# A change to a kernel

A Trainium2 kernel in Tile. Each change is traced through the code before it is run; then its result is given, and at the end why.

## The inputs

From the reference program:

~~~python
D_MODEL = 1024
BATCH = 1
SEQ = 512
DEPTH = 2
CHUNK = 64
RET_HEADS = 4
RET_DK = 128
RET_DV = 256
RET_QK = RET_HEADS * RET_DK
RET_V = RET_HEADS * RET_DV
ROPE_BASE = 10000.0
HG_HEADS = 8
HG_DK = 128
HG_DV = 128
HG_K = HG_HEADS * HG_DK
HG_V = HG_HEADS * HG_DV
HG_BLOCK = 16
SWA_HQ = 16
SWA_HKV = 4
SWA_HD = 64
SWA_Q = SWA_HQ * SWA_HD
SWA_KV = SWA_HKV * SWA_HD
SWA_WINDOW = 128
SWA_WIN_CHUNKS = SWA_WINDOW // CHUNK
D_FF = 2816
N_EXPERTS = 8
TOP_K = 2
D_EXP = 3584
N_DENSE = (DEPTH + 1) // 2
N_MOE = DEPTH // 2
LN_EPS = 1e-5
RMS_EPS = 1e-6
DN_ALPHA = (2.0 * DEPTH) ** 0.25
DN_BETA = (8.0 * DEPTH) ** -0.25
IN_SPLITS = (RET_QK, RET_QK, RET_V, RET_V,
             HG_K, HG_K, HG_V, HG_V,
             SWA_Q, SWA_KV, SWA_KV,
             D_MODEL, D_MODEL, D_MODEL)
N_IN = sum(IN_SPLITS)
kernel_name = "hybrid_retention_hgrn2_swa_moe_deepnorm"
_drawn_inputs = setup_inputs
def setup_inputs(seed: int = 0) -> dict:
    key = jax.random.key(seed)
    ks = jax.random.split(key, 24)
    f32 = jnp.float32
    D = D_MODEL
    def nrm(k, shape, scale):
        return jax.random.normal(k, shape, f32) * scale
    return {
        'x': nrm(ks[0], (BATCH, SEQ, D), 1.0),
        'ln_in_g': 1.0 + nrm(ks[1], (D,), 0.02),
        'ln_in_b': nrm(ks[2], (D,), 0.02),
        'w_in': nrm(ks[3], (DEPTH, D, N_IN), D ** -0.5),
        'ret_w_out': nrm(ks[4], (DEPTH, RET_V, D), DN_BETA * RET_V ** -0.5),
        'hgrn_lower_bounds': 1.0 + nrm(ks[5], (DEPTH, HG_K), 0.5),
        'hgrn_norm_g': 1.0 + nrm(ks[6], (DEPTH, HG_DV), 0.02),
        'hgrn_w_out': nrm(ks[7], (DEPTH, HG_V, D), DN_BETA * HG_V ** -0.5),
        'swa_sinks': nrm(ks[8], (DEPTH, SWA_HQ), 0.5),
        'swa_w_out': nrm(ks[9], (DEPTH, SWA_Q, D), DN_BETA * SWA_Q ** -0.5),
        'w_o': nrm(ks[10], (DEPTH, D, D), DN_BETA * D ** -0.5),
        'ln_mix_g': 1.0 + nrm(ks[11], (DEPTH, D), 0.02),
        'ln_mix_b': nrm(ks[12], (DEPTH, D), 0.02),
        'ffn_w_gate': nrm(ks[13], (N_DENSE, D, D_FF), D ** -0.5),
        'ffn_w_up': nrm(ks[14], (N_DENSE, D, D_FF), D ** -0.5),
        'ffn_w_down': nrm(ks[15], (N_DENSE, D_FF, D), DN_BETA * D_FF ** -0.5),
        'moe_router': nrm(ks[16], (N_MOE, D, N_EXPERTS), D ** -0.5),
        'moe_w_gate': nrm(ks[17], (N_MOE, N_EXPERTS, D, D_EXP), D ** -0.5),
        'moe_w_up': nrm(ks[18], (N_MOE, N_EXPERTS, D, D_EXP), D ** -0.5),
        'moe_w_down': nrm(ks[19], (N_MOE, N_EXPERTS, D_EXP, D), DN_BETA * D_EXP ** -0.5),
        'ln_ffn_g': 1.0 + nrm(ks[20], (DEPTH, D), 0.02),
        'ln_ffn_b': nrm(ks[21], (DEPTH, D), 0.02),
    }
def setup_inputs(seed=0):
    import zlib
    import numpy as np
    out = dict(_drawn_inputs(seed))
    spreads = {}
    factors = {'hgrn_norm_g': 8.0, 'swa_sinks': 8.0}
    for name, (base, spread) in spreads.items():
        noise = np.random.default_rng([zlib.crc32(name.encode()), seed]).standard_normal(out[name].shape)
        drawn = base * np.exp(spread * noise) if base else spread * noise
        out[name] = __import__('jax').numpy.asarray(drawn.astype(out[name].dtype))
    for name, factor in factors.items():
        out[name] = (out[name] * factor).astype(out[name].dtype)
    return out
~~~

## The kernel

This version passes the check below. Parts that the changes do not touch are left out, as marked.

~~~python
import math
from contextlib import ExitStack
import numpy as np
import concourse.bass as bass
import concourse.tile as tile
from concourse import mybir
F32 = mybir.dt.float32
FR = mybir.dt.float32r
BF = mybir.dt.bfloat16
F16 = mybir.dt.float16
I32 = mybir.dt.int32
U8 = mybir.dt.uint8
# ... lines 13 to 15 left out
PSUM = bass.MemoryType.PSUM
DRAM = bass.MemoryType.DRAM
P = 128
D = 1024
S = 512
NJ = S // P
KD = D // P
DEPTH = 2
RH, RDK, RDV = 4, 128, 256
HH = 8
HQ, HKV, HD = 16, 4, 64
GQ = HQ // HKV
DFF = 2816
KF = DFF // P
NE = 8
DEXP = 3584
KE = DEXP // P
LN_EPS = 1e-5
RMS_EPS = 1e-6
ALPHA = (2.0 * DEPTH) ** 0.25
# ... lines 36 to 41 stand in the diff
OFF = np.concatenate([[0], np.cumsum(SPLITS)]).tolist()
RQ, RK, RV, RG, HGQ, HGF, HGI, HGG, SQ, SK, SV, GA, GB, GC = range(14)
def swa_heads():
    return [(gp, i, par) for gp in range(HKV // 2) for i in range(GQ) for par in range(2)]
def col_chunk(w, cols):
    k = w.shape[0] // P
    return w[:, cols].reshape(k, P, len(cols)).transpose(1, 0, 2).reshape(P, -1)
def wide_chunks(w, cols, per):
    k = w.shape[0] // P
    t = w[:, cols].reshape(k // per, per, P, len(cols)).transpose(0, 2, 1, 3)
    return [t[i].reshape(P, -1) for i in range(k // per)]
def r_(a, n):
    return list(range(a, a + n))
def layer_stream(w_in, ret, hg, swa, w_o):
    def cols(part, a, n=128):
        return col_chunk(w_in, r_(OFF[part] + a, n))
    def wide(part, a):
        return wide_chunks(w_in, r_(OFF[part] + a, 512), 2)
    def gated(gate, wy):
        g = [cols(gate, 128 * d) for d in range(KD)]
        y = [col_chunk(wy, r_(128 * d, 128)) for d in range(KD)]
        o = g[:GATE_AHEAD]
        for d in range(KD):
            o.append(y[d])
            o += g[d + GATE_AHEAD:d + GATE_AHEAD + 1]
        return o
    def head(h):
        return [cols(HGF, 128 * h), cols(HGQ, 128 * h)]
    def ret_head(h):
        return [cols(RQ, 128 * h), cols(RK, 128 * h)]
    rows = []
    for gp, i, par in swa_heads():
        rows += r_(64 * ((2 * gp + par) * GQ + i), 64)
    out = wide(HGI, 0)
# ... lines 76 to 83 stand in the diff
    out += gated(GB, hg)
    out += gated(GA, ret)
    for half in range(2):
        out += wide_chunks(w_o, r_(512 * half, 512), 2)
    return np.ascontiguousarray(np.stack(out))
def ffn_stream(wg, wu, wd):
    out = []
    for f in range(KF):
        out.append(col_chunk(wg, r_(128 * f, 128)))
        out.append(col_chunk(wu, r_(128 * f, 128)))
    for half in range(2):
        out += wide_chunks(wd, r_(512 * half, 512), 2)
    return np.ascontiguousarray(np.stack(out))
def moe_gu(wg, wu):
    a = wg.reshape(NE, KD, P, KE, P)
    b = wu.reshape(NE, KD, P, KE, P)
    t = np.stack([a, b], 0)
    return np.ascontiguousarray(t.transpose(1, 4, 0, 3, 2, 5)).reshape(NE, KE, 2, P, KD * P)
def moe_down(wd):
    t = wd.reshape(NE, 4, 7, P, KD, P)
    return np.ascontiguousarray(t.transpose(0, 4, 1, 3, 2, 5)).reshape(NE, KD, 4, P, 7 * P)
def constants():
    c = {}
    c["ident"] = np.eye(P, dtype=np.float32)
    half = RDK // 2
    inv = (1.0 / (np.float32(10000.0) ** np.linspace(0.0, 1.0, half, dtype=np.float32))).astype(np.float32)
    ang = np.arange(S, dtype=np.float32)[None, :] * inv[:, None]
    cs, sn = np.cos(ang).astype(np.float32), np.sin(ang).astype(np.float32)
    c["rot"] = np.stack([np.concatenate([cs, cs], 0), np.concatenate([-sn, sn], 0)], 1)
    t = np.arange(S)[None, :] - np.arange(P)[:, None]
    dec = []
    for h in range(RH):
        lg = math.log(1.0 - 2.0 ** (-5.0 - h))
        dec.append(np.where(t >= 0, np.exp(np.maximum(t, 0) * lg) * RDK ** -0.5, 0.0))
    c["decay"] = np.ascontiguousarray(np.stack(dec, 1)).astype(np.float32)
# ... lines 119 to 126 left out
    c["iota"] = np.ascontiguousarray(np.broadcast_to(np.arange(CAP, dtype=np.float32)[None, :], (P, CAP)))
    e = np.arange(NE, dtype=np.float32)
# ... lines 129 to 132 left out
    c["tok"] = tk
    return c
class Stream:
    def __init__(self, nc, pool, ahead, raws, parts, half):
        self.nc, self.pool, self.ahead, self.raws, self.parts, self.half = nc, pool, ahead, raws, parts, half
# ... lines 138 to 140 left out
    def _prep(self):
        nc = self.nc
        ap = self.todo.pop(0)
        n = ap.shape[-1]
        raw = self.pool.tile([P, 1024], F32, name="raw", bufs=self.raws)
        nc.sync.dma_start(raw[:, :n], ap)
        hi = self.pool.tile([P, 1024], FR, name="whi", bufs=self.parts)
        lo = self.pool.tile([P, 1024], F16 if self.half else FR, name="wlo", bufs=self.parts)
        if self.half:
            nc.scalar.activation(hi[:, :n], raw[:, :n], AF.Copy, scale=WS)
            nc.vector.scalar_tensor_tensor(lo[:, :n], raw[:, :n], WS, hi[:, :n].bitcast(F32),
                                           op0=OP.mult, op1=OP.subtract)
        else:
            nc.scalar.activation(hi[:, :n], raw[:, :n], AF.Copy)
            nc.vector.tensor_tensor(lo[:, :n], raw[:, :n], hi[:, :n].bitcast(F32), OP.subtract)
        self.ready.append((hi, lo))
    def fill(self, n=None):
        while self.todo and len(self.ready) < (n or self.ahead):
            self._prep()
    def take(self, n=1):
        self.fill(n)
        r = [self.ready.pop(0) for _ in range(n)]
# ... lines 163 to 166 left out
def body(tc, A, out, dbg=None):
    nc = tc.nc
    es = ExitStack()
    const = es.enter_context(tc.tile_pool(name="const", bufs=1))
    es_h = ExitStack()
    spool = es_h.enter_context(tc.tile_pool(name="stream", bufs=1))
    hpool = es_h.enter_context(tc.tile_pool(name="hT", bufs=1))
    psM = es.enter_context(tc.tile_pool(name="psM", bufs=4, space=PSUM))
# ... lines 175 to 181 stand in the diff
    def load_const(name, shape, dt=F32):
        t = const.tile(shape, dt, name=name)
        G.dma_start(t, A[name])
# ... lines 185 to 190 stand in the diff
    V.memset(eps_ln, LN_EPS)
    eps_rms = const.tile([P, 1], F32, name="eps_rms")
    V.memset(eps_rms, RMS_EPS)
    zero1 = const.tile([P, 1], F32, name="zero1")
    V.memset(zero1, 0.0)
    def split_evac(ps, hi, lo, src_f32=None):
        SC.activation(hi, ps, AF.Copy)
        V.tensor_tensor(lo, ps, hi.bitcast(F32), OP.subtract)
    def mm3(ps, whi, wlo, xhi, xlo, first, last):
        T.matmul(ps, whi, xhi, start=first, stop=False)
        T.matmul(ps, whi, xlo, start=False, stop=False)
        T.matmul(ps, wlo, xhi, start=False, stop=last)
    hbuf = []
    def ln_tile(pool, j, r, gb, bb, hT, to_out):
        st = pool.tile([P, 2, 6], F32, name="ln_st", bufs=2)
        for q in range(2):
            V.bn_stats(st[:, q], r[:, 512 * q:512 * q + 512])
        mv = pool.tile([P, 4], F32, name="ln_mv", bufs=2)
        V.bn_aggr(mv[:, 0:2], st)
# ... lines 210 to 213 left out
        if to_out is not None:
            SY.dma_start(to_out[j * P:(j + 1) * P], r)
            return
        SC.dma_start(hbuf[0][j * P:(j + 1) * P], r)
        for kk in range(2):
            tp = psM.tile([P, 4, P], F32, name="mx")
            for k in range(4):
                T.transpose(tp[:, k], r[:, (4 * kk + k) * P:(4 * kk + k + 1) * P], ident)
            split_evac(tp, hT[0][:, 4 * kk:4 * kk + 4, j * P:(j + 1) * P],
                       hT[1][:, 4 * kk:4 * kk + 4, j * P:(j + 1) * P])
    def new_hT():
        hi = hpool.tile([P, KD, S], FR, name="hThi")
        lo = hpool.tile([P, KD, S], FR, name="hTlo")
        return hi, lo
    def new_hbuf(n):
        hb = dram.tile([S, D], F32, name=f"hspill{n}")
        hbuf[:] = [hb]
    def proj_f(hT, kn=KD):
        whi, wlo = stream.next()
        ps = psA.tile([P, S], F32, name="acc")
# ... lines 234 to 239 stand in the diff
        pss = []
        for i in range(n):
            ps = psA.tile([P, S], F32, name="acc")
            pss.append(ps)
        for th in range(2):
            tk = slice(256 * th, 256 * th + 256)
            for ps, (whi, wlo) in zip(pss, ws):
                for k in range(KD):
                    sl = slice(k * P, (k + 1) * P)
                    mm3(ps[:, tk], whi[:, sl], wlo[:, sl], hT[0][:, k, tk], hT[1][:, k, tk], k == 0, k == KD - 1)
        return pss
    def proj_t(xT, kn, per, n):
        pss = []
        for j in range(NJ):
            ps = psA.tile([P, n], F32, name="acc")
            pss.append(ps)
        def tile_(j, k, w, q):
            tj = slice(j * P, (j + 1) * P)
            sl = slice(q * n, (q + 1) * n)
            T.matmul(pss[j], xT[0][:, k, tj], w[0][:, sl], start=(k == 0), stop=False)
            T.matmul(pss[j], xT[0][:, k, tj], w[1][:, sl], start=False, stop=False)
            T.matmul(pss[j], xT[1][:, k, tj], w[0][:, sl], start=False, stop=(k == kn - 1))
        nch = kn // per
        last = min(4, nch)
        for c in range(nch - last):
            w = stream.next()
# ... lines 266 to 276 stand in the diff
        SC.dma_start(gb, rows(g_ap))
        bb = pool.tile([P, D], F32, name="ln_b", bufs=1)
        SC.dma_start(bb, rows(b_ap))
        old = hbuf[0]
        rs = []
        for j in range(NJ):
            r = pool.tile([P, D], F32, name="ln_r", bufs=4)
            SC.dma_start(r, old[j * P:(j + 1) * P])
            rs.append(r)
        new_hbuf(nxt)
        for half in range(2):
            pss = proj_t(xT, kn, per, 512)
            for j in range(NJ):
                sl = slice(512 * half, 512 * half + 512)
                V.scalar_tensor_tensor(rs[j][:, sl], rs[j][:, sl], ALPHA, pss[j], op0=OP.mult, op1=OP.add)
        hT = new_hT()
        for j in range(NJ):
            ln_tile(pool, j, rs[j], gb, bb, hT, None)
            if after is not None:
                after(j, hT)
        return hT
    def add_stream(name, n):
        stream.add([A[name][i] for i in range(n)])
    add_stream("w_l0", A["w_l0"].shape[0])
    add_stream("w_ffn", A["w_ffn"].shape[0])
    add_stream("w_l1", A["w_l1"].shape[0])
    hT = new_hT()
    new_hbuf("in")
    with tc.tile_pool(name="ln0", bufs=1) as pool:
        rs = []
        for j in range(NJ):
            r = pool.tile([P, D], F32, name="ln_r", bufs=4)
            SY.dma_start(r, A["x"][j * P:(j + 1) * P])
            rs.append(r)
            if j == 0:
                gb = pool.tile([P, D], F32, name="ln_g", bufs=1)
                SY.dma_start(gb, rows(A["ln_in_g"]))
                bb = pool.tile([P, D], F32, name="ln_b", bufs=1)
                SY.dma_start(bb, rows(A["ln_in_b"]))
# ... lines 316 to 319 left out
    with tc.tile_pool(name="cm", bufs=1) as pool:
        cm = pool.tile([P, NJ, P], F32, name="cm")
        G.dma_start(cm, A["cmask"])
# ... lines 323 to 325 left out
    G.dma_start(hng, A["hgrn_norm_g"].rearrange("l d -> (l d)")[None, :].broadcast_to([P, DEPTH * P])
                .rearrange("p (l d) -> p l d", l=DEPTH))
    sinks = const.tile([P, DEPTH, 2, 2, GQ], F32, name="sinks")
    G.dma_start(sinks.rearrange("p l a b i -> p (l a b i)"), rows(A["sinks"]))
    lbt = const.tile([P, DEPTH, HH], F32, name="lbt")
    G.dma_start(lbt, A["lower"])
    lbs = const.tile([P, 6, HH], F32, name="lbs")
    ad = []
    for i in range(2):
        t = const.tile([P, NJ, P], F32, name=f"adiag{i}")
        V.memset(t, 0.0)
        ad.append(t)
# ... lines 338 to 349 left out
    rt = const.tile([P, KD, 2, NE], FR, name="rt")
    tri = const.tile([P, P], BF, name="tri")
    tok = const.tile([P, NJ, 2], BF, name="tokb")
    with tc.tile_pool(name="rtr", bufs=1) as pool:
        raw = pool.tile([P, KD, NE], F32, name="rraw")
        G.dma_start(raw, A["router"])
        SC.activation(rt[:, :, 0], raw, AF.Copy)
        V.tensor_tensor(rt[:, :, 1], raw, rt[:, :, 0].bitcast(F32), OP.subtract)
        tri32 = pool.tile([P, P], F32, name="tri32")
        G.dma_start(tri32, A["tri"])
        V.tensor_copy(tri, tri32)
        tok32 = pool.tile([P, NJ, 2], F32, name="tok32")
        G.dma_start(tok32, A["tok"])
        V.tensor_copy(tok, tok32)
# ... lines 364 to 367 left out
    def gated_norm(pool, o_j, n, gate_j, width):
        ss = pool.tile([P, 2, NJ], F32, name="ss", bufs=2)
        scr = pool.tile([P, width], F32, name="scr", bufs=1)
        for j in range(n):
            SC.activation(scr, o_j[j], AF.Square, accum_out=ss[:, 0, j:j + 1])
        SC.activation(ss[:, 1, :n], ss[:, 0, :n], AF.Sqrt, bias=eps_rms, scale=1.0 / width)
        V.reciprocal(ss[:, 1, :n], ss[:, 1, :n])
        for j in range(n):
            V.scalar_tensor_tensor(gate_j[j], o_j[j], ss[:, 1, j:j + 1], gate_j[j], op0=OP.mult, op1=OP.mult)
    def to_branch(gate, c0, br, k):
        tp = psM.tile([P, NJ, P], F32, name="mx")
        for j in range(NJ):
# ... lines 380 to 387 stand in the diff
    def ret_qk(pool, hT, rot):
        qk = []
        for which in range(2):
            ps = proj_f(hT)
            sw = pool.tile([P, S], F32, name="sw", bufs=2)
            SC.activation(sw[0:64], ps[64:128], AF.Copy)
            SC.activation(sw[64:128], ps[0:64], AF.Copy)
            t = pool.tile([P, S], F32, name="rqk", bufs=4)
            V.tensor_tensor(t, ps, rot[:, 0], OP.mult)
            G.tensor_tensor(sw, sw, rot[:, 1], OP.mult)
            G.tensor_tensor(t, t, sw, OP.add)
            qk.append(t)
        return qk
    def ret_head(pool, h, qk, v, g, decay):
        hh = h % 2
        q, k = qk
        pt = []
        for i in range(NJ):
            n = S - i * P
            ps = psM.tile([P, S], F32, name="mx")
            T.matmul(ps[:, :n], k[:, i * P:(i + 1) * P], q[:, i * P:], start=True, stop=True)
# ... lines 409 to 423 stand in the diff
        k = pool.tile([P, S], F32, name="hk", bufs=2)
        SC.activation(f, ps, AF.Sigmoid)
        SC.activation(k, ps, AF.Sigmoid, scale=-1.0)
        if layer > 0:
            V.tensor_scalar(f, f, lbs[:, 4, h:h + 1], lbs[:, 3, h:h + 1], op0=OP.mult, op1=OP.add)
            V.tensor_scalar(k, k, lbs[:, 4, h:h + 1], None, op0=OP.mult)
        ps = proj_f(hT)
        q = pool.tile([P, S], F32, name="hq", bufs=3)
# ... lines 432 to 438 stand in the diff
            return t.rearrange("p (b two h) -> p b two h", two=2, h=hw)
        def double(hw):
            nb = S // (2 * hw)
            cv, ev = bl(c, hw), bl(e, hw)
            G.tensor_tensor(ev[:, :, 0], ev[:, :, 0],
                            cv[:, :, 1, hw - 1:hw].broadcast_to([P, nb, hw]), OP.mult)
# ... lines 445 to 447 left out
        SC.activation(e1[:, :, 0], c1[:, :, 1], AF.Copy)
        G.memset(e1[:, :, 1], 1.0)
# ... lines 450 to 457 left out
        qd = pool.tile([P, S], F32, name="hqd", bufs=2)
        kd = pool.tile([P, S], F32, name="hkd", bufs=2)
        qdv, kdv = bl(qd, 16), bl(kd, 16)
        V.tensor_tensor(qdv[:, :, 0], qv[:, :, 0], rv[:, :, 0], OP.mult)
        V.tensor_tensor(qdv[:, :, 1], qv[:, :, 1], cv[:, :, 1], OP.mult)
        G.tensor_tensor(kdv[:, :, 0], kv[:, :, 0], ev[:, :, 0], OP.mult)
        V.tensor_tensor(kdv[:, :, 1], kv[:, :, 1], rv[:, :, 1], OP.mult)
        ql, kl = {}, {}
        for hw in (32, 64, 128, 256):
            double(hw // 2)
            nb = S // (2 * hw)
            ql[hw] = pool.tile([P, nb, hw], F32, name=f"ql{hw}", bufs=2)
# ... lines 470 to 475 stand in the diff
            T.matmul(pd[:, j], kd[:, j * P:(j + 1) * P], qd[:, j * P:(j + 1) * P], start=True, stop=True)
        V.copy_predicated(a, cmask, pd)
        pl = psM.tile([P, 2, NJ, 64], F32, name="mx")
        for j in range(NJ):
            T.matmul(pl[0:64, 0, j], kl[32][:, 2 * j:2 * j + 2].rearrange("p a b -> p (a b)"),
                     ql[32][:, 2 * j:2 * j + 2].rearrange("p a b -> p (a b)"), start=True, stop=True)
            T.matmul(pl[0:64, 1, j], kl[64][:, j], ql[64][:, j], start=True, stop=True)
        SC.activation(a[0:32, :, 32:64], pl[0:32, 0, :, 0:32], AF.Copy)
        SC.activation(a[64:96, :, 96:128], pl[32:64, 0, :, 32:64], AF.Copy)
        SC.activation(a[0:64, :, 64:128], pl[0:64, 1], AF.Copy)
        px = psM.tile([P, 2, 256], F32, name="mx")
        for i in range(2):
            T.matmul(px[:, i], kl[256][:, 0, i * P:(i + 1) * P], ql[256][:, 0], start=True, stop=True)
        ax = pool.tile([P, 2, 256], F32, name="ax", bufs=1)
        SC.activation(ax, px, AF.Copy)
        py = psM.tile([P, 2, P], F32, name="mx")
        for i in range(2):
# ... lines 493 to 498 stand in the diff
            if j % 2:
                terms.append((ay[:, j // 2], j - 1))
            if j >= 2:
                terms += [(ax[:, i, (j - 2) * P:(j - 1) * P], i) for i in range(2)]
# ... lines 503 to 539 stand in the diff
        khi, klo = [], []
        lo_, hi_ = slice(0, 64), slice(64, 128)
        for c in range(2):
            ps = proj_f(hT)
            for rp in (lo_, hi_):
                kh = pool.tile([P, S], FR, name="skh", bufs=4)
                kl = pool.tile([P, S], FR, name="skl", bufs=4)
                for dst in (lo_, hi_):
                    SC.activation(kh[dst], ps[rp], AF.Copy)
                for dst in (lo_, hi_):
                    V.tensor_tensor(kl[dst], ps[rp], kh[rp].bitcast(F32), OP.subtract)
                khi.append(kh)
                klo.append(kl)
        v = pool.tile([P, NJ, 256], F32, name="sv", bufs=1)
        for j, ps in enumerate(proj_t(hT, KD, 4, 256)):
            SC.activation(v[:, j], ps, AF.Copy)
# ... lines 556 to 562 stand in the diff
                for i2 in range(2):
                    qj = q[:, 2 * ii + i2, j * P:(j + 1) * P]
                    T.matmul(ps[:, i2, w0:], qj, khi[g][:, kw], start=True, stop=False)
# ... lines 566 to 572 stand in the diff
            V.tensor_scalar(st[:, 1], st[:, 0], -1.0, None, op0=OP.mult)
            V.tensor_tensor(st[:, 2], sk, st[:, 0], OP.subtract)
            SC.activation(st[:, 2], st[:, 2], AF.Exp)
            for i in range(GQ):
                SC.activation(s[:, i, w0:], s[:, i, w0:], AF.Exp, bias=st[:, 1, i:i + 1], scale=HD ** -0.5,
                              accum_out=st[:, 3, i:i + 1])
            V.tensor_tensor(st[:, 3], st[:, 3], st[:, 2], OP.add)
# ... lines 580 to 603 stand in the diff
                ps = proj_f(hT)
                for i, own, oth in ((2 * a, lo_, hi_), (2 * a + 1, hi_, lo_)):
# ... lines 606 to 625 stand in the diff
            if first:
                V.tensor_tensor(mg[d], ps, sg, OP.mult)
            else:
                V.tensor_tensor(sg, ps, sg, OP.mult)
                if fin is None:
                    G.tensor_tensor(mg[d], mg[d], sg, OP.add)
                else:
                    G.tensor_tensor(sg, mg[d], sg, OP.add)
                    SC.activation(fin[0][:, d], sg, AF.Copy)
                    V.tensor_tensor(fin[1][:, d], sg, fin[0][:, d].bitcast(F32), OP.subtract)
            if d + GATE_AHEAD < KD:
                gate()
    def pair(pool, name):
        hi = pool.tile([P, KD, S], FR, name=name + "hi", bufs=1)
        lo = pool.tile([P, KD, S], FR, name=name + "lo", bufs=1)
        return hi, lo
    def mixers(layer, hT, g_ap, b_ap, after=None):
        def pool_(name, side=None, waits="tile"):
            es_ = ExitStack()
            return es_, es_.enter_context(tc.tile_pool(name=name, bufs=1, reuse_waits=waits, side=side))
        e_bp, bp = pool_("mixb")
        e_tok, tok = pool_("tok", "right")
        v0 = token_major(tok, "tokv", hT, AF.Copy)
# ... lines 649 to 658 stand in the diff
        for d in range(KD):
# ... lines 660 to 685 stand in the diff
        e_ln, pool = pool_("lnp")
# ... lines 687 to 692 stand in the diff
            hi = pool.tile([P, KF, S], FR, name="hidhi")
            lo = pool.tile([P, KF, S], FR, name="hidlo")
            with tc.tile_pool(name="lnf", bufs=1, reuse_waits="tile") as lp:
                first = proj_f_halves(hT, 4)
                for f in range(KF):
                    pg = first.pop(0) if first else proj_f(hT)
                    t = lp.tile([P, S], F32, name="fg", bufs=2)
                    SC.activation(t, pg, AF.Silu)
                    pu = first.pop(0) if first else proj_f(hT)
                    V.tensor_tensor(t, pu, t, OP.mult)
                    SC.activation(hi[:, f], t, AF.Copy)
                    V.tensor_tensor(lo[:, f], t, hi[:, f].bitcast(F32), OP.subtract)
                return out_ln(lp, (hi, lo), KF, 2, g_ap, b_ap, "f")
    def overflow(pool, e, hT, ovd, acc):
        ow = pool.tile([P, NJ], F32, name="ow")
        SY.dma_start(ow, ovd[bass.ds(e, 1)].rearrange("o p j -> (o p) j"))
        def weight(ap, n):
            raw = pool.tile([P, 1024], F32, name="oraw")
            SY.dma_start(raw[:, :n], ap.rearrange("o p c -> (o p) c"))
            hi = pool.tile([P, 1024], FR, name="ohi")
            SC.activation(hi[:, :n], raw[:, :n], AF.Copy)
            lo = pool.tile([P, 1024], FR, name="olo")
            V.tensor_tensor(lo[:, :n], raw[:, :n], hi[:, :n].bitcast(F32), OP.subtract)
            return hi, lo
        half = KE // 4
        for part in range(4):
            hhi = pool.tile([P, half, S], FR, name="ohhi")
            hlo = pool.tile([P, half, S], FR, name="ohlo")
            for f in range(half):
                pss = []
                for q in range(2):
                    hi, lo = weight(A["w_gu"][bass.ds(e, 1), half * part + f, q], KD * P)
                    ps = psA.tile([P, S], F32, name="acc")
                    for k in range(KD):
                        sl = slice(k * P, (k + 1) * P)
                        mm3(ps, hi[:, sl], lo[:, sl], hT[0][:, k], hT[1][:, k], k == 0, k == KD - 1)
                    pss.append(ps)
                t = pool.tile([P, S], F32, name="ot")
                SC.activation(t, pss[0], AF.Silu)
                V.tensor_tensor(t, pss[1], t, OP.mult)
                SC.activation(hhi[:, f], t, AF.Copy)
                V.tensor_tensor(hlo[:, f], t, hhi[:, f].bitcast(F32), OP.subtract)
            for d in range(KD):
                ps = psA.tile([P, S], F32, name="acc")
                hi, lo = weight(A["w_dn"][bass.ds(e, 1), d, part], half * P)
                for f in range(half):
                    sl = slice(f * P, (f + 1) * P)
                    mm3(ps, hi[:, sl], lo[:, sl], hhi[:, f], hlo[:, f], f == 0, f == half - 1)
                t = pool.tile([P, S], F32, name="ot")
                SC.activation(t, ps, AF.Copy)
                tp = psM.tile([P, NJ, P], F32, name="mx")
                for j in range(NJ):
                    T.transpose(tp[:, j], t[:, j * P:(j + 1) * P], ident)
# ... lines 746 to 749 left out
    def route(j, hT):
        if j == 0:
            t = psM.tile([P, NJ, NE], F32, name="mx")
            route_ps.append(t)
        pl = route_ps[0][:, j]
        tj = slice(j * P, (j + 1) * P)
        for k in range(KD):
            mm3(pl, hT[0][:, k, tj], hT[1][:, k, tj], rt[:, k, 0], rt[:, k, 1], k == 0, k == KD - 1)
    def moe(hT, g_ap, b_ap):
        with tc.tile_pool(name="route", bufs=1, side="right") as mp, ExitStack() as psg_:
# ... lines 760 to 762 left out
            SC.activation(lg, route_ps[0], AF.Copy)
            dump("logits", lg)
# ... lines 765 to 783 left out
            pr = psM.tile([P, NJ, NE], F32, name="mx")
            for j in range(NJ):
                for i in range(j + 1):
                    T.matmul(pr[:, j], tri if i == j else ones, selb[:, i], start=(i == 0), stop=(i == j))
            rank = mp.tile([P, NJ, NE], F32, name="rank")
            SC.activation(rank, pr, AF.Copy)
            def gather(e):
                xg = mp.tile([P, KD, 2, CAP], FR, name="xg", bufs=2)
                xh = mp.tile([P, KD, CAP], F16, name="xh", bufs=2)
# ... lines 793 to 796 left out
                for b0, bn in blocks:
                    pi = psM.tile([P, 2], F32, name="mx")
                    for j in range(NJ):
                        T.matmul(pi[:bn], o1[:, j, b0:b0 + bn], tok[:, j], start=(j == 0), stop=(j == NJ - 1))
# ... lines 801 to 805 left out
                    G.indirect_dma_start(out=xt[:bn], out_offset=None, in_=hsrc[:, :],
                                         in_offset=bass.IndirectOffsetOnAxis(ap=ix[:bn, :1], axis=0))
                    for kk in range(2):
                        tp = psM.tile([P, 4, P], F32, name="mx")
                        for k in range(4):
                            T.transpose(tp[:, k, :bn], xt[:bn, (4 * kk + k) * P:(4 * kk + k + 1) * P],
                                        ident[:bn, :bn])
                        x0 = xg[:, 4 * kk:4 * kk + 4, 0, b0:b0 + bn]
                        SC.activation(x0, tp[:, :, :bn], AF.Copy, scale=XS)
                        V.scalar_tensor_tensor(xg[:, 4 * kk:4 * kk + 4, 1, b0:b0 + bn], tp[:, :, :bn], XS,
                                               x0.bitcast(F32), op0=OP.mult, op1=OP.subtract)
                        G.tensor_copy(xh[:, 4 * kk:4 * kk + 4, b0:b0 + bn],
# ... lines 818 to 820 left out
            dump("xg", xg[0][:, :, 0].bitcast(F32))
# ... lines 822 to 851 left out
            pc = psM.tile([P, NE], F32, name="mx")
            for j in range(NJ):
                T.matmul(pc, ones, selb[:, j], start=(j == 0), stop=(j == NJ - 1))
# ... lines 855 to 867 left out
            for j in range(NJ):
                SC.dma_start(acc[:, j], hsrc[j * P:(j + 1) * P])
                SC.activation(acc[:, j], acc[:, j], AF.Copy, scale=ALPHA)
            n_more = nc.values_load(nxi[0:1, 0:1], min_val=0, max_val=NE,
                                    skip_runtime_bounds_check_because="a comparison times the number of experts")
            with tc.tile_pool(name="over", bufs=1) as op_:
# ... lines 874 to 877 left out
            es_acc.close()
            es_h.close()
            e_st = ExitStack()
            stream = Stream(nc, e_st.enter_context(tc.tile_pool(name="stream2", bufs=1)), 3, 6, 4, True)
            for e in range(NE):
                stream.add([A["w_gu"][e, f, q] for f in range(KE) for q in range(2)])
                stream.add([A["w_dn"][e, d, c] for d in range(KD) for c in range(4)])
            stream.fill()
            psG = psg_.enter_context(tc.tile_pool(name="psG", bufs=2, space=PSUM))
            bp_ = ExitStack()
            bp = bp_.enter_context(tc.tile_pool(name="experts", bufs=1, reuse_waits="tile"))
            def flat(ps):
                return ps[:, :2 * CAP].rearrange("p (a c) -> p a c", a=2)
            def accumulate(jobs, n):
                for ps, w, x, first, last in jobs:
                    for k in range(n):
                        T.matmul(ps, w[0][:, k * P:(k + 1) * P], x(k)[0], start=(first and k == 0), stop=False)
                for ps, w, x, first, last in jobs:
                    for k in range(n):
                        T.matmul(ps[:, 0], w[1][:, k * P:(k + 1) * P], x(k)[1], start=False,
                                 stop=(last and k == n - 1))
            def expert(e, xs, nxt):
                xg, xh = xs
                hid = []
                for f in range(KE):
                    ps = psG.tile([P, 2, 512], F32, name="gu", bufs=2)
                    ws = stream.take(2)
                    accumulate([(flat(ps[:, q]), ws[q], lambda k: (xg[:, k], xh[:, k]), True, True)
                                for q in range(2)], KD)
                    t = bp.tile([P, 2, CAP], F32, name="gt", bufs=2)
                    SC.activation(t, ps[:, :, CAP:2 * CAP], AF.Copy)
                    V.tensor_tensor(t, ps[:, :, :CAP], t, OP.add)
                    s = bp.tile([P, CAP], F32, name="gs", bufs=2)
                    SC.activation(s, t[:, 0], AF.Silu, scale=1.0 / (WS * XS))
                    G.tensor_tensor(s, s, t[:, 1], OP.mult)
                    hd = bp.tile([P, 2, CAP], FR, name="hd", bufs=KE + 6)
                    SC.activation(hd[:, 0], s, AF.Copy, scale=1.0 / WS)
                    V.scalar_tensor_tensor(hd[:, 1], s, 1.0 / WS, hd[:, 0].bitcast(F32),
                                           op0=OP.mult, op1=OP.subtract)
                    hh = bp.tile([P, CAP], F16, name="hh", bufs=KE + 6)
                    G.tensor_copy(hh, hd[:, 0].bitcast(F32))
                    hid.append((hd, hh))
                    if f == KE // 2 and nxt is not None:
                        nxt.append(gather(e + 1))
                yt = bp.tile([P, KD, CAP], F32, name="yt", bufs=1)
                for d in range(KD):
                    ps = psM.tile([P, 512], F32, name="mx")
# ... lines 925 to 929 left out
                    SC.activation(yt[:, d], pv[:, 1], AF.Copy, scale=1.0 / (WS * XS))
                    V.scalar_tensor_tensor(yt[:, d], pv[:, 0], 1.0 / (WS * XS), yt[:, d], op0=OP.mult, op1=OP.add)
                for b0, bn in blocks:
                    ys = bp.tile([P, D], F32, name="ys", bufs=2)
                    for kk in range(2):
                        tp = psM.tile([P, 4, P], F32, name="mx")
                        for k in range(4):
                            T.transpose(tp[:bn, k], yt[:, 4 * kk + k, b0:b0 + bn], ident)
                        SC.activation(ys[:bn, 512 * kk:512 * kk + 512], tp[:bn].rearrange("p a b -> p (a b)"), AF.Copy)
# ... lines 939 to 942 left out
            dump("sl", sl)
            dump("wt", wt)
            def combine(j, src, idx, w):
                y = bp.tile([P, D], F32, name="yg", bufs=2)
                G.indirect_dma_start(out=y, out_offset=None, in_=src[:, :],
# ... lines 948 to 958 left out
            gb = bp.tile([P, D], F32, name="ln_g")
            SC.dma_start(gb, rows(g_ap))
            bb = bp.tile([P, D], F32, name="ln_b")
# ... lines 962 to 968 left out
    hT = mixers(0, hT, A["ln_mix_g"][0], A["ln_mix_b"][0])
    dump("hT_m0", hT[0].bitcast(F32))
    if stages >= 2:
        hT = dense_ffn(hT, A["ln_ffn_g"][0], A["ln_ffn_b"][0])
        dump("hT_f0", hT[0].bitcast(F32))
    if stages >= 3:
        hT = mixers(1, hT, A["ln_mix_g"][1], A["ln_mix_b"][1], route if stages >= 4 else None)
# ... lines 976 to 1010 left out
~~~

## The check

Each version is built for the chip and then run in the instruction-level simulator with its race detector on. The run must end, and the outputs must be finite and agree with the reference within bounds. A version can fail by a data race, a semaphore race, a deadlock, NaN or inf, wrong values, a read of memory that it has not written, or a refusal by the build. The simulator fills memory that was never written with NaN and refuses most reads of bytes that still belong to an earlier tile. Tile gives a tile its slot at its first write; tiles of one tag take their slots in the order in which the code first writes them, while other ready work may be reordered; a deadlock over slots is found when the kernel is built.

## Change 1, to the kernel above

~~~diff
--- before.py
+++ after.py
@@ -36,6 +36,7 @@
 CAP = 160
 NEG = -1e30
 GATE_AHEAD = 2
+LAT_H = 13.0
 WS = 4096.0
 XS = 1.0 / 64.0
 SPLITS = (512, 512, 1024, 1024, 1024, 1024, 1024, 1024, 1024, 256, 256, 1024, 1024, 1024)
@@ -76,8 +77,10 @@
     out += [cols(SK, 128 * c) for c in range(2)]
     out += wide_chunks(w_in, r_(OFF[SV], 256), 4)
     out += [cols(SQ, 128 * c) for c in range(8)]
-    out += head(0) + wide(HGG, 0) + head(1) + head(2) + wide(HGI, 512) + head(3)
-    out += head(4) + wide(HGG, 512) + head(5) + head(6) + head(7)
+    out += wide(HGG, 0) + head(0) + head(1) + wide(HGI, 512)
+    for h in range(2, HH):
+        out += head(h)
+    out += wide(HGG, 512)
     out += gated(GC, swa[rows])
     for half in range(2):
         out += wide(RV, 512 * half) + ret_head(2 * half) + wide(RG, 512 * half) + ret_head(2 * half + 1)
@@ -175,7 +178,7 @@
     dram = es.enter_context(tc.tile_pool(name="dram", bufs=1, space=DRAM))
     es_acc = ExitStack()
     psA = es_acc.enter_context(tc.tile_pool(name="psA", bufs=4, space=PSUM))
-    V, SC, G, T, SY = nc.vector, nc.scalar, nc.gpsimd, nc.tensor, nc.sync
+    V, SC, G, SY = nc.vector, nc.scalar, nc.gpsimd, nc.sync
     def dump(name, ap):
         if dbg is not None and name in dbg:
             G.dma_start(dbg[name], ap)
@@ -185,6 +188,46 @@
         return t
     ident = load_const("ident", [P, P])
     stream = Stream(nc, spool, 2, 3, 4, False)
+    es.enter_context(tc.manual_schedule(engines={mybir.EngineType.PE}))
+    class PE:
+        clock = 0.0
+        @classmethod
+        def matmul(cls, out_, lhsT, rhs, start, stop):
+            n = 1
+            for d in rhs.shape[1:]:
+                n *= d
+            t = n / 2400.0
+            if rhs.dtype == F32:
+                t *= 4
+            elif rhs.dtype == FR:
+                t = max(t, 0.107)
+            cls.clock += max(t, 0.03)
+            nc.tensor.matmul(out_, lhsT, rhs, start=start, stop=stop)
+        @classmethod
+        def transpose(cls, out_, in_, idn):
+            cls.clock += 0.107
+            nc.tensor.transpose(out_, in_, idn)
+    T = PE
+    later = []
+    flushing = []
+    def soon(after, fn, *a):
+        task = (PE.clock + after, fn, a)
+        if flushing:
+            later.insert(1, task)
+        else:
+            later.append(task)
+            later.sort(key=lambda t: t[0])
+    def tick(budget=4.0):
+        end = PE.clock + budget
+        while later and later[0][0] <= PE.clock < end:
+            _, fn, a = later.pop(0)
+            fn(*a)
+    def flush():
+        flushing.append(1)
+        while later:
+            _, fn, a = later.pop(0)
+            fn(*a)
+        flushing.clear()
     def rows(ap):
         return ap[None, :].broadcast_to([P, ap.shape[-1]])
     eps_ln = const.tile([P, 1], F32, name="eps_ln")
@@ -234,6 +277,7 @@
         for k in range(kn):
             sl = slice(k * P, (k + 1) * P)
             mm3(ps, whi[:, sl], wlo[:, sl], hT[0][:, k], hT[1][:, k], k == 0, k == kn - 1)
+        tick()
         return ps
     def proj_f_halves(hT, n):
         ws = stream.take(n)
@@ -266,11 +310,13 @@
             for j in range(NJ):
                 for q in range(per):
                     tile_(j, c * per + q, w, q)
+            tick()
         ws = stream.take(last)
         for j in range(NJ):
             for i, w in enumerate(ws):
                 for q in range(per):
                     tile_(j, (nch - last + i) * per + q, w, q)
+            tick()
         return pss
     def out_ln(pool, xT, kn, per, g_ap, b_ap, nxt, after=None):
         gb = pool.tile([P, D], F32, name="ln_g", bufs=1)
@@ -380,8 +426,9 @@
             T.transpose(tp[:, j], gate[:, j, c0:c0 + P], ident)
         tf = tp.rearrange("p a b -> p (a b)")
         split_evac(tf, br[0][:, k], br[1][:, k])
-    def token_major(tok, name, hT, func):
-        t = tok.tile([P, NJ, 512], F32, name=name, bufs=2)
+    def token_major(tok, name, hT, func, t=None):
+        if t is None:
+            t = tok.tile([P, NJ, 512], F32, name=name)
         for j, ps in enumerate(proj_t(hT, KD, 2, 512)):
             SC.activation(t[:, j], ps, func)
         return t
@@ -409,15 +456,17 @@
             p = pool.tile([P, n], F32, name=f"rp{i}", bufs=1)
             V.tensor_tensor(p, ps[:, :n], decay[:, h, :n], OP.mult)
             pt.append(p)
-        os_ = []
-        for jj in range(2):
-            ps = psM.tile([P, 2, RDV], F32, name="mx")
-            for j in (2 * jj, 2 * jj + 1):
-                for i in range(j + 1):
-                    T.matmul(ps[:, j % 2], pt[i][:, (j - i) * P:(j - i + 1) * P],
-                             v[:, i, hh * RDV:(hh + 1) * RDV], start=(i == 0), stop=(i == j))
-                os_.append(ps[:, j % 2])
-        gated_norm(pool, os_, NJ, [g[:, j, hh * RDV:(hh + 1) * RDV] for j in range(NJ)], RDV)
+        def values():
+            os_ = []
+            for jj in range(2):
+                ps = psM.tile([P, 2, RDV], F32, name="mx")
+                for j in (2 * jj, 2 * jj + 1):
+                    for i in range(j + 1):
+                        T.matmul(ps[:, j % 2], pt[i][:, (j - i) * P:(j - i + 1) * P],
+                                 v[:, i, hh * RDV:(hh + 1) * RDV], start=(i == 0), stop=(i == j))
+                    os_.append(ps[:, j % 2])
+            gated_norm(pool, os_, NJ, [g[:, j, hh * RDV:(hh + 1) * RDV] for j in range(NJ)], RDV)
+        soon(3.5, values)
     def hgrn_in(pool, layer, h, hT):
         ps = proj_f(hT)
         f = pool.tile([P, S], F32, name="hf", bufs=3)
@@ -432,7 +481,6 @@
         SC.activation(q, ps, AF.Copy)
         return f, k, q
     def hgrn_head(pool, h, fkq, v, g):
-        hh = h % 4
         c, k, q = fkq
         e = pool.tile([P, S], F32, name="he", bufs=2)
         def bl(t, hw):
@@ -470,6 +518,9 @@
             kl[hw] = pool.tile([P, nb, hw], F32, name=f"kl{hw}", bufs=2)
             V.tensor_tensor(ql[hw], bl(q, hw)[:, :, 1], bl(c, hw)[:, :, 1], OP.mult)
             G.tensor_tensor(kl[hw], bl(k, hw)[:, :, 0], bl(e, hw)[:, :, 0], OP.mult)
+        soon(LAT_H, hgrn_scores, pool, h, qd, kd, ql, kl, v, g)
+    def hgrn_scores(pool, h, qd, kd, ql, kl, v, g):
+        hh = h % 4
         a = ad[h % 2]
         pd = psM.tile([P, NJ, P], F32, name="mx")
         for j in range(NJ):
@@ -493,6 +544,8 @@
             T.matmul(py[:, i], kl[128][:, i], ql[128][:, i], start=True, stop=True)
         ay = pool.tile([P, 2, P], F32, name="ay", bufs=1)
         SC.activation(ay, py, AF.Copy)
+        soon(2.5, hgrn_values, pool, hh, a, ax, ay, v, g)
+    def hgrn_values(pool, hh, a, ax, ay, v, g):
         po = psM.tile([P, NJ, P], F32, name="mx")
         for j in range(NJ):
             terms = [(a[:, j], j)]
@@ -503,37 +556,33 @@
             for n, (l, i) in enumerate(terms):
                 T.matmul(po[:, j], l, v[:, i, hh * P:(hh + 1) * P], start=(n == 0), stop=(n == len(terms) - 1))
         gated_norm(pool, [po[:, j] for j in range(NJ)], NJ, [g[:, j, hh * P:(hh + 1) * P] for j in range(NJ)], P)
-    def hgrn_gate(tok, layer, hT):
-        g = token_major(tok, "tokg", hT, AF.Silu)
+    def hgrn_gate(tok, layer, hT, g=None):
+        g = token_major(tok, "tokg", hT, AF.Silu, g)
         for j in range(NJ):
             gv = g[:, j].rearrange("p (a d) -> p a d", a=4)
             G.tensor_tensor(gv, gv, hng[:, layer:layer + 1].broadcast_to([P, 4, P]), OP.mult)
         return g
-    def hgrn(pool, tok, layer, hT, v0):
-        vs, gs = [v0, None], [None, None]
-        def finish(h, x):
-            hgrn_head(pool, h, x, vs[h // 4], gs[h // 4])
+    def hgrn(pool, tok, layer, hT, v0, g0):
+        vs, gs = [v0, None], [g0, None]
         if layer > 0:
             lower_bounds()
-        for grp in range(2):
-            x = hgrn_in(pool, layer, 4 * grp, hT)
-            gs[grp] = hgrn_gate(tok, layer, hT)
-            finish(4 * grp, x)
-            for i in (1, 2):
-                finish(4 * grp + i, hgrn_in(pool, layer, 4 * grp + i, hT))
-            if grp == 0:
+        for h in range(HH):
+            if h == 2:
                 vs[1] = token_major(tok, "tokv", hT, AF.Copy)
-            finish(4 * grp + 3, hgrn_in(pool, layer, 4 * grp + 3, hT))
+            if h == HH // 2:
+                gs[1] = tok.tile([P, NJ, 512], F32, name="tokg")
+            hgrn_head(pool, h, hgrn_in(pool, layer, h, hT), vs[h // 4], gs[h // 4])
+        hgrn_gate(tok, layer, hT, gs[1])
         return gs
     def retention(pool, tok, hT, rot, decay):
         gs = []
         for half in range(2):
-            v = token_major(tok, "tokv", hT, AF.Copy)
+            v = token_major(tok[half], "tokv", hT, AF.Copy)
             qk = ret_qk(pool, hT, rot)
-            g = token_major(tok, "tokg", hT, AF.Silu)
-            ret_head(pool, 2 * half, qk, v, g, decay)
+            g = token_major(tok[half], "tokg", hT, AF.Silu)
+            soon(0.0, ret_head, pool, 2 * half, qk, v, g, decay)
             qk = ret_qk(pool, hT, rot)
-            ret_head(pool, 2 * half + 1, qk, v, g, decay)
+            soon(4.5, ret_head, pool, 2 * half + 1, qk, v, g, decay)
             gs.append(g)
         return gs
     def swa(pool, layer, hT, br):
@@ -556,7 +605,7 @@
         def scores(g, j, q):
             w0 = P if j == 0 else 0
             nw = 256 - w0
-            s = pool.tile([P, GQ, 256], F32, name="ssb", bufs=3)
+            s = pool.tile([P, GQ, 256], F32, name="ssb", bufs=5)
             kw = slice((j - 1) * P + w0, (j + 1) * P)
             for ii in range(2):
                 ps = psM.tile([P, 2, 256], F32, name="mx")
@@ -566,7 +615,7 @@
                     T.matmul(ps[:, i2, w0:], qj, klo[g][:, kw], start=False, stop=True)
                 V.tensor_tensor(s[:, 2 * ii:2 * ii + 2, w0:], ps[:, :, w0:],
                                 wmask[:, None, w0:].broadcast_to([P, 2, nw]), OP.add)
-            st = pool.tile([P, 4, GQ], F32, name="sst", bufs=5)
+            st = pool.tile([P, 4, GQ], F32, name="sst", bufs=6)
             sk = sinks[:, layer, g // 2, g % 2]
             V.tensor_reduce(st[:, 0], s[:, :, w0:], AX.X, OP.max)
             V.scalar_tensor_tensor(st[:, 0], st[:, 0], HD ** -0.5, sk, op0=OP.mult, op1=OP.max)
@@ -580,24 +629,27 @@
             V.reciprocal(st[:, 3], st[:, 3])
             G.tensor_tensor(s[:, :, w0:], s[:, :, w0:], st[:, 3, :, None].broadcast_to([P, GQ, nw]), OP.mult)
             return s
-        def values(g, j, s):
-            gp, par = divmod(g, 2)
-            rp = slice(64 * par, 64 * par + 64)
+        def turn(g, j, s):
             us = [1] if j == 0 else [0, 1]
             pts = []
             for u in us:
                 tp = psM.tile([P, GQ, P], F32, name="mx")
                 for i in range(GQ):
                     T.transpose(tp[:, i], s[:, i, u * P:(u + 1) * P], ident)
-                pt = pool.tile([P, GQ, P], F32, name="spt", bufs=2)
+                pt = pool.tile([P, GQ, P], F32, name="spt", bufs=4)
                 SC.activation(pt, tp, AF.Copy)
-                pts.append(pt)
+                pts.append((u, pt))
+            soon(1.5, values, g, j, pts)
+        def values(g, j, pts):
+            gp, par = divmod(g, 2)
+            rp = slice(64 * par, 64 * par + 64)
             po = psM.tile([P, GQ, P], F32, name="mx")
-            for u, pt in zip(us, pts):
-                T.matmul(po[rp], v[:, j - 1 + u, 64 * g:64 * g + 64], pt, start=(u == us[0]), stop=(u == 1))
+            for u, pt in pts:
+                T.matmul(po[rp], v[:, j - 1 + u, 64 * g:64 * g + 64], pt, start=(u == pts[0][0]), stop=(u == 1))
             split_evac(po[rp], br[0][rp, gp * GQ:(gp + 1) * GQ, j * P:(j + 1) * P],
                        br[1][rp, gp * GQ:(gp + 1) * GQ, j * P:(j + 1) * P])
-        units = []
+        def unit(g, j, q):
+            soon(8.0, turn, g, j, scores(g, j, q))
         for g in range(HKV):
             q = pool.tile([P, GQ, S], FR, name="sqt", bufs=2)
             for a in range(2):
@@ -606,20 +658,19 @@
                     SC.activation(q[own, i], ps[own], AF.Copy)
                     V.tensor_tensor(q[oth, i], ps[own], q[own, i].bitcast(F32), OP.subtract)
             for j in range(NJ):
-                units.append((g, j, scores(g, j, q)))
-                if len(units) > 2:
-                    values(*units.pop(0))
-        while units:
-            values(*units.pop(0))
-    def gate_merge(pool, hT, br, mg, first, fin):
+                soon(1.5, unit, g, j, q)
+    def gate_merge(pool, hT, br, mg, first, fin, tasks=()):
         sgs = []
         def gate():
             ps = proj_f(hT)
             sg = pool.tile([P, S], F32, name="sg", bufs=GATE_AHEAD + 1)
             SC.activation(sg, ps, AF.Sigmoid)
             sgs.append(sg)
-        for _ in range(GATE_AHEAD):
+        tasks = list(tasks)
+        for i in range(GATE_AHEAD):
             gate()
+            for _ in range((len(tasks) + GATE_AHEAD - 1 - i) // (GATE_AHEAD - i)):
+                tasks.pop(0)()
         for d in range(KD):
             ps = proj_f(br)
             sg = sgs[d]
@@ -649,10 +700,13 @@
         e_swa, pool = pool_("swa")
         br = pair(bp, "br")
         swa(pool, layer, hT, br)
-        dump(f"swa{layer}", br[0].bitcast(F32))
+        g0 = hgrn_gate(tok, layer, hT)
+        flush()
         e_swa.close()
         e_hgr, pool = pool_("hgr")
-        gs = hgrn(pool, tok, layer, hT, v0)
+        e_tok2, tok2 = pool_("tok2", "right")
+        gs = hgrn(pool, tok2, layer, hT, v0, g0)
+        flush()
         e_hgr.close()
         e_mg, mgp = pool_("mgp")
         mg = []
@@ -660,26 +714,26 @@
             t = mgp.tile([P, S], F32, name=f"mg{d}")
             mg.append(t)
         gate_merge(bp, hT, br, mg, True, None)
+        dump(f"swa{layer}", br[0].bitcast(F32))
         br = pair(bp, "br")
         for h in range(HH):
-            to_branch(gs[h // 4], (h % 4) * P, br, h)
-        dump(f"hgrn{layer}", br[0].bitcast(F32))
+            soon(1.0 + 4 * h, to_branch, gs[h // 4], (h % 4) * P, br, h)
         e_ret, pool = pool_("ret")
         rot = pool.tile([P, 2, S], F32, name="rot")
         G.dma_start(rot, A["rot"])
         decay = pool.tile([P, RH, S], F32, name="decay")
         G.dma_start(decay, A["decay"])
-        gs = retention(pool, tok, hT, rot, decay)
+        gs = retention(pool, [tok, tok2], hT, rot, decay)
+        gate_merge(bp, hT, br, mg, False, None)
+        dump(f"hgrn{layer}", br[0].bitcast(F32))
+        br = pair(bp, "br")
+        flush()
         e_ret.close()
-        gate_merge(bp, hT, br, mg, False, None)
-        br = pair(bp, "br")
-        for k in range(KD):
-            to_branch(gs[k // 4], (k % 4) * P, br, k)
-        dump(f"ret{layer}", br[0].bitcast(F32))
-        e_tok.close()
+        tasks = [lambda k=k: to_branch(gs[k // 4], (k % 4) * P, br, k) for k in range(KD)]
         e_fin, fp = pool_("fin", "right")
         fin = pair(fp, "fin")
-        gate_merge(bp, hT, br, mg, False, fin)
+        gate_merge(bp, hT, br, mg, False, fin, tasks)
+        dump(f"ret{layer}", br[0].bitcast(F32))
         dump(f"mg{layer}", fin[0].bitcast(F32))
         e_mg.close()
         e_bp.close()
@@ -687,6 +741,8 @@
         hT = out_ln(pool, fin, KD, 2, g_ap, b_ap, f"m{layer}", after)
         e_ln.close()
         e_fin.close()
+        e_tok2.close()
+        e_tok.close()
         return hT
     def dense_ffn(hT, g_ap, b_ap):
         with tc.tile_pool(name="ffn", bufs=1, reuse_waits="tile") as pool:
~~~

### Trace

1. The hunks in order.
- `LAT_H = 13.0`, a delay.
- Weight stream reordered: `wide(HGG, 0)`, heads 0 and 1, `wide(HGI, 512)`, heads 2 to 7, `wide(HGG, 512)`.
- `T` becomes class `PE` with a clock; `tc.manual_schedule` on PE; queue `later` with `soon`, `tick`, `flush`.
- `tick()` added in `proj_f` and `proj_t` (psA tag `acc`, 4 banks).
- `token_major` drops `bufs=2` and takes a ready tile.
- `ret_head` defers `values` (psM `mx`, `rp{i}` bufs 1).
- `hgrn_head` split into scores and values (`ad`, `ax`, `ay`, `hqd`, `ql*`).
- `hgrn_gate` takes `g`; `hgrn` rewritten; `gs[1]` is created at h=4 and filled after the loop.
- `retention` uses pools `tok`, `tok2` and defers `ret_head`.
- swa: `ssb` 5, `sst` 6, `spt` 4; tasks `unit`, `turn`, `values`.
- `gate_merge` takes `tasks`.
- `mixers`: new pool `tok2`, two added flush points plus one, deferred `to_branch`, `e_ret` and `e_tok` close later.

2. Does the stream match its consumers? Consumption runs HGI0, SK, SV, SQ, then `g0` takes HGG0. Then come heads 0 and 1, `vs[1]` at h=2 takes HGI512, heads 2 to 7 follow, and `hgrn_gate` takes HGG512. GC, retention, GB, GA and w_o keep their order. No deferred task calls `stream`, so the order agrees.

3. The clock. One `proj_f` is 24 matmuls of 512/2400 = 0.213, total 5.12. A 512-wide `proj_t` with `kn` = `KD` and `per` = 2 has `nch` = 4 and `last` = 4, so the chunk loop is empty. It has four `j` trips of 5.12, each ending in `tick()`. A tick runs due tasks until 4.0 more clock is spent.

4. Who writes `gs[1]` before the first read? `gs[1] = tok.tile(..., name="tokg")` at h=4 writes nothing. The first write is `SC.activation(t[:, j], ps, func)` in `token_major`, traced only after `proj_t` has returned, so after all four ticks of the HGG512 projection. The reader is `gated_norm` in `hgrn_values`: `V.scalar_tensor_tensor(gate_j[j], o_j[j], ss[...], gate_j[j], ...)` reads `g[:, j, hh*P:(hh+1)*P]` as its second input. The question is whether `hgrn_values` for h=4 is traced before that activation.

5. Task costs. `hgrn_scores`: `pd` is 4 fp32 matmuls of 128 columns, 0.853. `pl` is 8 of 64 columns, 0.853. `px` is 2 of 256 columns, 0.853, and `py` is 0.427. The total is 2.99. `hgrn_values` has 1+2+3+4 = 10 terms, 2.13.

6. The loop by hand, with clock 0 at `hgrn_head(0)`.
- S0 is due at 13. Head 1's ticks come at 5.12 and 10.24, so S1 is due at 23.24.
- `vs[1]` tick at 15.36: S0 runs to 18.35, V0 is due at 20.85.
- Tick 23.47: V0 to 25.6, S1 to 28.59. Tick 33.71: V1 to 35.84. Tick 40.96 is idle.
- Head 2 ends at 51.2 (S2 due 64.2). Head 3 ends at 61.44 (S3 due 74.44).
- Head 4, tick 66.56: S2 to 69.55. Tick 74.67: V2, S3 to 79.79. S4 is due at 92.79, V3 at 82.29.
- Head 5, tick 84.91: V3 to 87.04. Tick 92.16 has nothing due. S5 is due at 105.16.
- Head 6, tick 97.28: S4 to 100.27, V4 due at 102.77. Tick 105.39: `hgrn_values` for h=4 runs.

7. At clock 105.39 head 7 has not begun and `hgrn_gate(tok, layer, hT, gs[1])` lies after it. V4 was given `gs[4 // 4]`, the tile from h=4, and reads `gs[1][:, j, 0:128]` for j = 0..3. No instruction has written those bytes under that tile. The margin is head 7's 10.24 plus the gate's 20.48, so small errors in the costs cannot change the order. V5 and V6 also fall before the activation: S5 runs at that same tick, and S6 and S7 become due during the projection.

8. What the read meets. Tag `tokg` in `tok2` is new, and the pool sits in space on the right side that earlier pools may have used. The first access is a read and write in one instruction, so the bytes are either never written or still an earlier tile's. The simulator refuses the second kind of read. In the first case it is equally a read of unwritten memory. Were the read let through, the product would be overwritten by the later Silu activation, which would leave heads 4 to 6 without their output in `gs[1]` and give wrong values. The lines do not show the builder's handling of a first access that reads.

9. Earlier places: swa, psA. A tick runs before `proj_f` returns `ps`, but tasks use only psM, so no `acc` slot is wanted inside a tick. In `proj_t` the four `acc` tiles are evacuated after the last tick, and tasks do not wait on them.

10. swa, `sqt` bufs 2. Units of g are queued after q(g) is traced. Each unit costs 8 × 0.107 = 0.86 (less at j=0), so all four run at the first tick of g+1, at +5.12. q(g+2) is first written two projections later, after those reads are traced. That order leaves no cycle.

11. swa, `ssb` 5 and `spt` 4, which matter because PE now keeps trace order.
- Turns of g are due 8.0 after their unit, at about 13.9 to 16.6. They are missed at the second tick of g+1 (about 13.7) only if none is due. They run at the first tick of g+2, and sorting puts them ahead of the new units, which are due later than 15.2 only in part.
- The order there is turn0 (13.9 to 14.0), turn1 (14.8), then units at 15.2 ahead of turn2 (15.7) and turn3 (16.5).
- Live `s` tiles would be 2 old plus up to 4 new. The tick spends 0.43 + 0.86 on two turns, then four units start before 4.0 is spent (1.29, 1.72, 2.58, 3.44). That makes six `s` tiles against 5 slots.

12. Step 11 needs exact times. With the g=0 queueing time as 0, units run from 5.12 and end at 5.55, 6.41, 7.26 and 8.12 (j=0 uses 128 columns, still 8 × 0.107 = 0.86 through the FR floor).
- Corrected ends are 5.98, 6.83, 7.69, 8.54, so turns are due at 13.98, 14.83, 15.69, 16.54.
- The second tick is at 13.66, and units of g=1 are due at 15.16.
- The sixth `s` write on VectorE needs turn2's transposes, traced later on PE. The matmuls of that unit need only two `mx` slots, and turn2 needs the other two. With four banks PE can pass unit 4 and reach turn2 once earlier evacuations finish. The slot can then free, so a deadlock is possible but not shown. Lines 556 to 572 are partly left out.

13. Later places. In retention, `tok[0]` reuses `tokv` and `tokg` with bufs 1. The write of the new `tokg` needs `to_branch` 0..3 (due 1 to 13), which run during the first 20.48 projection. `e_tok` stays open beside `e_fin`, so SBUF use grows there, but the total cannot be formed from the printed lines. `e_fin` now opens above `tok2` and closes first, which keeps stack order.

14. Weighing. The read of `gs[1]` in step 7 follows from the trace order on every schedule. A slot deadlock (step 12) or a space refusal (step 13) would come first, at build, but neither is established. The forecast is a refused read of unwritten or stale memory in `gated_norm` for head 4 of layer 0.

Verdict before the run: it reads memory that it has not written, or goes out of bounds (chance of passing: 3 in 100).

### Result

The version deadlocked.

~~~text
DeadlockException: Deadlock detected!
Tile spt_1112 (needed by I-1113, InstActivation from kernel.py::640) is waiting for a slot of tag 'spt' (without tag= or offset=, a tile's tag is its name) of pool 'swa' (bufs=4); all of that tag's slots are held by spt_1039, spt_1046, spt_1053, spt_1060.
Tile whi_1296 (needed by I-1298, InstActivation from kernel.py::157) is waiting for a slot of tag 'whi' (without tag= or offset=, a tile's tag is its name) of pool 'stream' (bufs=4); all of that tag's slots are held by whi_1005, whi_1078, whi_1167, whi_1290.
Tile mx_1135 (needed by I-1136, InstMatmult from kernel.py::209) is waiting for a slot of tag 'mx' (without tag= or offset=, a tile's tag is its name) of pool 'psM' (bufs=4); all of that tag's slots are held by mx_1107, mx_1114, mx_1121, mx_1128.
Tile raw_1708 (needed by I-1709, InstDMACopy from kernel.py::149) is waiting for a slot of tag 'raw' (without tag= or offset=, a tile's tag is its name) of pool 'stream' (bufs=3); all of that tag's slots are held by raw_1294, raw_1300, raw_1306.
If the tiles on a line above must be live at the same time, raise bufs= for their tag or give some of them another tag.
  line 1063, in kernel: with tile.TileContext(nc) as tc:
~~~

## Trying a fix

`spt_1039` to `spt_1060` are the tiles of the g=0 turns for j=2 and j=3. Late turns have earlier due times than the `values` tasks queued 1.5 later. At the first tick of g=3, turns 0, 1 and 2 of g=1 precede `values` for g=0, j=2. Their five transposed tiles fill `mx_1107` to `mx_1128` and want `mx_1135`. `spt_1112` waits for that `values`, which manual PE order puts later. The line `soon(1.5, values, g, j, pts)` set it off. Repair must force overdue values before a third turn. More `spt` slots would only move the limit. The same slip threatens `ssb` (step 12), so `unit` forces overdue turns. Separately, step 7's unwritten `gs[1]` holds, so its projection and weights move before head 4.

~~~diff
--- before.py
+++ after.py
@@ -80,6 +80,7 @@
     out += wide(HGG, 0) + head(0) + head(1) + wide(HGI, 512)
     for h in range(2, HH):
+        if h == HH // 2:
+            out += wide(HGG, 512)
         out += head(h)
-    out += wide(HGG, 512)
     out += gated(GC, swa[rows])
     for half in range(2):
@@ -571,7 +572,6 @@
                 vs[1] = token_major(tok, "tokv", hT, AF.Copy)
             if h == HH // 2:
-                gs[1] = tok.tile([P, NJ, 512], F32, name="tokg")
+                gs[1] = hgrn_gate(tok, layer, hT)
             hgrn_head(pool, h, hgrn_in(pool, layer, h, hT), vs[h // 4], gs[h // 4])
-        hgrn_gate(tok, layer, hT, gs[1])
         return gs
     def retention(pool, tok, hT, rot, decay):
@@ -630,5 +630,11 @@
             G.tensor_tensor(s[:, :, w0:], s[:, :, w0:], st[:, 3, :, None].broadcast_to([P, GQ, nw]), OP.mult)
             return s
+        scored, turned = {}, {}
+        def run(pending, fn, key):
+            if key in pending:
+                fn(*key, pending.pop(key))
         def turn(g, j, s):
+            while len(turned) > 1:
+                run(turned, values, next(iter(turned)))
             us = [1] if j == 0 else [0, 1]
             pts = []
@@ -640,5 +646,6 @@
                 SC.activation(pt, tp, AF.Copy)
                 pts.append((u, pt))
-            soon(1.5, values, g, j, pts)
+            turned[g, j] = pts
+            soon(1.5, run, turned, values, (g, j))
         def values(g, j, pts):
             gp, par = divmod(g, 2)
@@ -650,5 +657,8 @@
                        br[1][rp, gp * GQ:(gp + 1) * GQ, j * P:(j + 1) * P])
         def unit(g, j, q):
-            soon(8.0, turn, g, j, scores(g, j, q))
+            while len(scored) > 4:
+                run(scored, turn, next(iter(scored)))
+            scored[g, j] = scores(g, j, q)
+            soon(8.0, run, scored, turn, (g, j))
         for g in range(HKV):
             q = pool.tile([P, GQ, S], FR, name="sqt", bufs=2)
~~~

At most one turn is pending when the next begins, so live `spt` tiles number at most four, and `ssb` tiles at most five. Each reused slot then has its reader earlier in PE order. A task run early is skipped when its time comes. The second gate is written before head 4, with the weight stream in the same order. No tile is added. Remaining risks are SBUF space for `tok2` beside other pools and a hidden slot cycle in later stages. Chance of passing: 66 in 100.

The patched version passed the check.

The build now completes, which bears out the slot cycle. No run tested the `gs[1]` and `ssb` hunks alone, and nothing ran on a chip. The patch cures the fault for the check and keeps the deferral. It gives up the gate projection after head 7 and the delay of forced tasks. "More `spt` slots would only move the limit" goes too far: the task order is fixed, so enough slots for its peak of live tiles would also break this cycle, if SBUF has room; that was not run. The one-slot `ax` and `ay` remain unguarded.

## Why change 1 failed

By the message and the code, a tile waits until its tag has a free slot, and PE, held to trace order by `tc.manual_schedule`, cannot pass a blocked instruction. Before the change, `values` made and consumed `pts` in one call, so each reader was traced before the next transposes. The second rule, from step 7, was not run alone: a tile's write must be traced before its first read.

On a chip. The build stops while the instructions are being ordered, so no program exists and nothing reaches a chip.

The trace in hindsight. Step 11 opened with "`ssb` 5 and `spt` 4, which matter because PE now keeps trace order", then counted only `s` tiles. Step 12 stopped at "a deadlock is possible but not shown". It let evacuations free the `mx` slots, but `SC.activation(pt, tp, AF.Copy)` also needs an `spt` slot. Its due times (13.98 to 16.54) were right, and carrying the ticks on to 38.00 would have shown the cycle from printed lines. The `ssb` excess it followed clears once turn(0,2) runs.

Step 11's unit offsets should be 1.28, 2.14, 3.00, 3.85; six `s` tiles still result. Step 11 also says that the turns of g run at the first tick of g+2, but only turn(0,0) and turn(0,1) run at 18.78; turn(0,2) and turn(0,3) wait for 28.61. Step 10 is false twice: a unit costs 0.86 at j=0 too, and the units of g=2 do not run at the first tick of g=3, whose budget goes to turns and values(0,2). Step 12 calls lines 556 to 572 partly left out, but the kernel and the diff print them all. Step 8 names heads 4 to 6, but `hgrn_values` for head 7 is also traced before the activation, at the projection's third tick (146.35 on step 6's clock).

The early read of `gs[1]` in step 7 holds by the code, but the build stopped before it could be run, and the patched version no longer has it. Step 14 ranked it first because the slot count was left unfinished.

To carry over. When an engine is pinned to trace order and a producer is split from its consumer through a time-sorted task queue, run the queue tick by tick until it repeats or drains. At each task, count the live tiles of every tag against `bufs`, including PSUM tiles that cannot be evacuated while the destination tag is full.
